# A change to a kernel

A Trainium2 kernel in Tile. Each change is traced through the code before it is run; then its result is given, and at the end why.

## The inputs

From the reference program:

~~~python
D_MODEL = 1024
BATCH = 1
SEQ = 512
DEPTH = 2
N_MEM = 256
NORM_EPS = 1e-6
NEG_INF = -1e30
ATTN_BLOCK = 128
LRU_WIDTH = 1024
LRU_BLOCKS = 16
LRU_BLOCK_DIM = LRU_WIDTH // LRU_BLOCKS
CONV_WIDTH = 4
LRU_C = 8.0
LRU_A_MIN = 0.9
LRU_A_MAX = 0.999
DIL_GROUPS = ((128, 1), (512, 4), (2048, 16))
DIL_HEADS = 4
DIL_HEAD_DIM = 128
DIL_WIDTH = DIL_HEADS * DIL_HEAD_DIM
DIL_QKV = len(DIL_GROUPS) * DIL_WIDTH
MEM_HEADS = 4
MEM_HEAD_DIM = 64
MEM_WIDTH = MEM_HEADS * MEM_HEAD_DIM
NSA_HEADS = 16
NSA_KV_GROUPS = 2
NSA_HEADS_PER_GROUP = NSA_HEADS // NSA_KV_GROUPS
NSA_HEAD_DIM = 64
NSA_WIDTH = NSA_HEADS * NSA_HEAD_DIM
NSA_KV = NSA_KV_GROUPS * NSA_HEAD_DIM
CMP_BLOCK = 32
CMP_STRIDE = 16
SLC_BLOCK = 64
SLC_TOP_N = 8
WIN_SIZE = 512
PHI_HIDDEN = 256
SEL_FORCE = 1e6
N_EVEN = (DEPTH + 1) // 2
N_ODD = DEPTH // 2
HAWK_IN_SPLITS = (LRU_WIDTH, LRU_WIDTH, DIL_QKV, DIL_QKV, DIL_QKV, DIL_WIDTH, MEM_WIDTH, MEM_WIDTH)
HAWK_IN = sum(HAWK_IN_SPLITS)
MEM_LEN = 256
def setup_inputs(seed=0):
    out = dict(first_inputs(seed))
    for name, value in second_inputs(seed + 1).items():
        if name != "x":
            out[name + "_2"] = value
    return out
def setup_inputs(seed=0):
    import zlib
    import numpy as np
    out = dict(_drawn_inputs(seed))
    spreads = {}
    factors = {'hawk_norm': 5.693,
     'hawk_gate_a_b': 8.0,
     'hawk_gate_x_b': 8.0,
     'hawk_mem_norm': 8.0,
     'nsa_norm': 7.273,
     'nsa_pe_k': 8.0,
     'nsa_pe_v': 2.949,
     'nsa_mem_norm': 8.0,
     'mem_2': 3.609,
     'lambda_q1_2': 4.649,
     'lambda_k1_2': 4.924,
     'lambda_q2_2': 8.0,
     'lambda_k2_2': 6.804,
     'diff_subln_g_2': 38.924,
     'w_mem_kv_2': 3.529,
     'w_br_mem_2': 3.528,
     'router_bias_2': 6.895}
    for name, (base, spread) in spreads.items():
        noise = np.random.default_rng([zlib.crc32(name.encode()), seed]).standard_normal(out[name].shape)
        drawn = base * np.exp(spread * noise) if base else spread * noise
        out[name] = __import__('jax').numpy.asarray(drawn.astype(out[name].dtype))
    for name, factor in factors.items():
        out[name] = (out[name] * factor).astype(out[name].dtype)
    return out
~~~

## The kernel

This version passes the check below. Parts that the changes do not touch are left out, as marked.

~~~python
import math
from contextlib import ExitStack, contextmanager
import concourse.bass as bass
import concourse.tile as tile
from concourse import mybir
from concourse.masks import make_identity
F32 = mybir.dt.float32
F32R = mybir.dt.float32r
BF16 = mybir.dt.bfloat16
I32 = mybir.dt.int32
AF = mybir.ActivationFunctionType
OP = mybir.AluOpType
AX = mybir.AxisListType
PSUM = bass.MemoryType.PSUM
DRAM = bass.MemoryType.DRAM
P = 128
T = 512
D = 1024
# ... lines 19 to 28 left out
ALPHA = 4.0 ** 0.25
N_OV = 7
RAW = 6, 2
ORDER = (0, 2, 1, 2, 0, 2, 2, 1, 2, 0, 2, 1)
SLOTS = (16 + N_OV) * P
T2 = (26, 30, 45, 26)
def slopes(n):
    return [float(2.0 ** (-8.0 * (i + 1) / n)) for i in range(n)]
class K:
    def __init__(self, tc, I, es):
        self.tc, self.nc, self.I = tc, tc.nc, I
        pool = lambda name, bufs=1, **kw: es.enter_context(tc.tile_pool(name=name, bufs=bufs, **kw))
# ... lines 41 to 47 stand in the diff
        old = getattr(self, "ph", None), getattr(self, "pp", None), getattr(self, "bufs", None)
        self.bufs = {"t2": t2, "e": e, "r": r, "pj": pj, "ps": ps, "pt": pt, "po": po}
        with self.tc.tile_pool(name=name, bufs=1) as self.ph:
            with self.tc.tile_pool(name=name + "p", bufs=1, space=PSUM) as self.pp:
                yield
        self.ph, self.pp, self.bufs = old
    def t2(self, dt=F32, name="t"):
        return self.ph.tile([P, 512], dt, name=name, tag="t2", bufs=self.bufs["t2"])
    def rt(self, name="r", dt=F32):
# ... lines 57 to 62 left out
    def x2(self):
        return [self.t2(F32, "x") for _ in range(2)]
    def small(self, shape, dt=F32, name="s", bufs=3):
        return self.ph.tile([P] + list(shape), dt, name=name, tag=name, bufs=bufs)
    def pj(self, name="pj"):
        return self.pp.tile([P, 512], F32, name=name, tag="pj", bufs=self.bufs["pj"])
    def ps(self, name="ps"):
        return self.pp.tile([P, 512], F32, name=name, tag="ps", bufs=self.bufs["ps"])
    def pt(self, name="pt"):
        return self.pp.tile([P, 512], F32, name=name, tag="pt", bufs=self.bufs["pt"])
    def po(self, name="po"):
        return self.pp.tile([P, 512], F32, name=name, tag="po", bufs=self.bufs["po"])
    def hi(self, out, src, scale=1.0, bias=None):
        if bias is not None or not isinstance(scale, float):
            self.nc.scalar.activation(out, src, AF.Identity, bias=0.0 if bias is None else bias, scale=scale)
        elif scale == 1.0:
            self.nc.scalar.copy(out, src)
        else:
            self.nc.scalar.activation(out, src, AF.Copy, scale=scale)
    def lo(self, out, src, h, scale=1.0):
        if isinstance(scale, float) and scale == 1.0:
            self.nc.vector.tensor_tensor(out, src, h.bitcast(F32), op=OP.subtract)
        else:
            self.nc.vector.scalar_tensor_tensor(out, src, scale, h.bitcast(F32), op0=OP.mult, op1=OP.subtract)
    def split(self, src, scale=1.0, name="y"):
        h, l = self.t2(F32R, name + "h"), self.t2(F32R, name + "l")
        n = src.shape[-1]
        self.hi(h[:, :n], src, scale)
        self.lo(l[:, :n], src, h[:, :n], scale)
        return h, l
    def chunk(self, pieces, kt=4):
        raw = self.wp.tile([P, 4, 256], F32, name="wr", tag="wr", bufs=4)
        wh = self.wp.tile([P, 4, 256], F32R, name="wh", tag="wh", bufs=3)
        wl = self.wp.tile([P, 4, 256], F32R, name="wl", tag="wl", bufs=3)
        c = 0
        for ap in pieces:
            n = ap.shape[1]
            self.nc.sync.dma_start(raw[:, :kt, c:c + n], ap.rearrange("(k p) c -> p k c", p=P))
            c += n
        self.nc.scalar.copy(wh[:, :kt, :c], raw[:, :kt, :c])
        ins = self.nc.vector.tensor_tensor(wl[:, :kt, :c], raw[:, :kt, :c], wh[:, :kt, :c].bitcast(F32), op=OP.subtract)
        if self.later:
            with self.tc.issue_after(ins.ins):
                self.later.pop()()
        return wh, wl
    def wcols(self, W, c0, n=256, k0=0, kt=8):
        out = []
        for k in range(0, kt, 4):
            m = min(4, kt - k)
            r0 = (k0 + k) * P
            ws = W if isinstance(W, list) else [(W, c0, n)]
            h, l = self.chunk([w[r0:r0 + m * P, a:a + b] for w, a, b in ws], m)
            out += [(h[:, i], l[:, i]) for i in range(m)]
        return out
    def mm3(self, ps, a, b, first, last):
        mm = self.nc.tensor.matmul
        mm(ps, a[0], b[0], start=first, stop=False)
        mm(ps, a[0], b[1], start=False, stop=False)
        mm(ps, a[1], b[0], start=False, stop=last)
    def fm(self, w, x, n=512, cols=2):
        for j in range(cols):
            ps = self.pj()
            for k in range(len(w)):
# ... lines 126 to 135 stand in the diff
        for k in range(len(w)):
            for a, tok in enumerate(toks):
                d = ps[:, a * n:(a + 1) * n]
                end = k == len(w) - 1
                mm(d, tok(x[k][0]), w[k][0][:, :n], start=k == 0 and a == 0, stop=False, skip_group_check=True)
                mm(d, tok(x[k][0]), w[k][1][:, :n], start=False, stop=False, skip_group_check=True)
                mm(d, tok(x[k][1]), w[k][0][:, :n], start=False, stop=end, skip_group_check=True)
    def rsqrt(self, y, v, n):
        nc = self.nc
        t = self.small([16], name="rs")[:, :n]
# ... lines 146 to 155 left out
    def rms(self, x, eps=1e-6):
        nc = self.nc
        s = self.small([5], name="rms")
        out = self.x2()
# ... lines 160 to 162 left out
        nc.vector.tensor_scalar(s[:, 2:3], s[:, 2:3], 1.0 / D, eps, op0=OP.mult, op1=OP.add)
# ... lines 164 to 167 left out
    def features(self, xs, i0, out, g=None, b=None):
        nc = self.nc
        c = slice(i0 * P, (i0 + 2) * P)
        for k in range(0, 8, 2):
            ps = self.pt()
            for u in range(2):
                f = (k + u) % 4 * P
                for a in range(2):
                    nc.tensor.transpose(ps[:, (2 * u + a) * P:(2 * u + a + 1) * P], xs[a][k // 4][:, f:f + P], self.ident)
            for u in range(2):
                if len(out) < 8:
                    out.append(self.xt())
# ... lines 180 to 182 left out
                if b is not None:
                    t = self.t2(F32, "xb")[:, :256]
                    nc.vector.tensor_scalar(t, src, gk, b[:, k + u:k + u + 1], op0=OP.mult, op1=OP.add)
                    self.hi(h, t)
                    self.lo(l, t, h)
                else:
                    self.hi(h, src, gk)
                    self.lo(l, src, h, gk)
    def load_x(self, src, i):
        x = self.x2()
# ... lines 193 to 195 left out
    def constants(self):
        nc, I, cp = self.nc, self.I, self.cp
        self.ident = cp.tile([P, P], F32, name="ident")
        make_identity(nc, self.ident)
# ... lines 200 to 206 left out
        for r in rows:
            src = self.ph.tile([P, P], F32, name=f"vrow{len(self.vec)}")
            n = 0
            for name, a, m in r:
                ap = I[name]
                flat = bass.AP(tensor=ap.tensor, offset=ap.offset + a * P, ap=[[P, m], [1, P]])
# ... lines 213 to 215 left out
            nc.tensor.transpose(ps[:, :n], src[:n], self.ident[:n, :n])
# ... lines 217 to 234 left out
    def mem_x(self, name, gain, halves=None, pair=None):
        nc = self.nc
        def own():
            t = self.t2(F32R, "mx")
            return t[:, :256], t[:, 256:]
        pair = pair or own
        xs = []
        for i in range(2):
            m = (halves or self.x2)()
            for h in range(2):
                nc.sync.dma_start(m[h], self.I[name][0, i * P:(i + 1) * P, h * 512:(h + 1) * 512])
            xs.append(m if gain is None else self.rms(m))
        out = []
        for k in range(8):
            ps = self.pt()
            for i in range(2):
                nc.tensor.transpose(ps[:, i * P:(i + 1) * P], xs[i][k // 4][:, k % 4 * P:(k % 4 + 1) * P], self.ident)
            h, l = pair()
            g = 1.0 if gain is None else gain[:, k:k + 1]
            self.hi(h, ps[:, :256], g)
            self.lo(l, ps[:, :256], h, g)
            out.append((h, l))
        return out
    def mem_kv(self, x, W, hd):
# ... lines 259 to 261 left out
        for c in range(0, kw, 256):
# ... lines 263 to 265 left out
            for j, ps in enumerate(self.fm(w, x, n=256)):
                if hd == 128:
                    self.hi(h[j], ps[:, :256])
                    self.lo(l[j], ps[:, :256], h[j])
# ... lines 270 to 280 left out
        for c in range(0, kw, 256):
            w = self.wcols(W, kw + c)
            ps = self.pj()
            self.tm2(w, x, [lambda v, i=i: v[:, i * P:(i + 1) * P] for i in range(2)], ps)
            for i in range(2):
                nc.scalar.copy(vs[i][:, c:c + 256], ps[:, i * 256:(i + 1) * 256])
        return khs, kls, vs
    def dup(self, ps, hs, ls):
        for a in range(2):
            src = ps[a * 64:(a + 1) * 64]
            for b in range(2):
                self.hi(hs[a][b * 64:(b + 1) * 64], src)
            for b in range(2):
                self.lo(ls[a][b * 64:(b + 1) * 64], src, hs[a][a * 64:(a + 1) * 64])
    def qstack(self, ps, scale, n=512):
        out = []
        for a in range(2):
            q = self.t2(F32R, "q2")
            src = ps[a * 64:(a + 1) * 64, :n]
            hh = q[a * 64:(a + 1) * 64, :n]
            sc = scale[a] if isinstance(scale, list) else scale
            self.hi(hh, src, sc)
            self.lo(q[(1 - a) * 64:(2 - a) * 64, :n], src, hh, sc)
            out.append(q)
        return out
    def scores(self, ps, q, kh, kl, i, n):
        mm = self.nc.tensor.matmul
        c = slice(i * P, (i + 1) * P)
# ... lines 309 to 315 left out
    def softmax_neg(self, e, ps, bias, m, l, scale=1.0):
        nc = self.nc
        nc.vector.tensor_tensor_reduce(out=e, in0=ps, in1=bias, scale=scale, scalar=3e38, op0=OP.add, op1=OP.min,
                                       accum_out=m)
        nc.scalar.activation(e, e, AF.Exp, scale=-1.0, bias=m, accum_out=l)
    def mem_attn(self, q, kv, hd, h, po, half):
# ... lines 322 to 324 left out
        s = self.small([12], name="ms")
# ... lines 326 to 339 left out
        for j in range(2):
            pt = self.pt()
            for i in range(4):
                nc.tensor.transpose(pt[:, i * P:(i + 1) * P], e[:, i * 256 + j * P:i * 256 + (j + 1) * P], self.ident)
            t = self.t2(F32, "pT")
            nc.scalar.copy(t, pt)
            pts.append(t)
        for j in range(2):
            nc.tensor.matmul(po, vs[j][:, h * hd:(h + 1) * hd], pts[j], start=j == 0, stop=j == 1)
    def silu2(self, ps, n=512):
        nc = self.nc
        t = self.t2(F32, "sz")[:, :n]
        nc.scalar.activation(t, ps, AF.Tanh, scale=0.5)
        nc.vector.scalar_tensor_tensor(t, t, 1.0, ps, op0=OP.add, op1=OP.mult)
        return t
    def out_proj(self, y, W, k0, xs):
        nc = self.nc
        for c in range(0, D, 256):
            w = self.wcols(W, c, k0=k0, kt=len(y))
            for i in range(0, 4, 2):
                ps = self.pj()
# ... lines 361 to 382 left out
    def hawk(self, x, after, prep):
        nc, I = self.nc, self.I
        W = I["hawk_w_in"][0]
# ... lines 386 to 412 left out
        xs = [self.load_x(I["x"][0], i) for i in range(4)]
# ... lines 414 to 476 left out
    def dilated(self, W, x, sp, sl, nscale, dx, d1, d2):
        nc = self.nc
        st = [self.small([4, 2, 2], name=f"st{g}") for g in range(3)]
# ... lines 480 to 598 left out
        for ps in self.fm(self.wcols(W, c0), x):
# ... lines 600 to 611 left out
        nc, I = self.nc, self.I
        X = []
        for name, ps in (("nsa_pe_k", psk), ("nsa_pe_v", psv)):
# ... lines 615 to 625 left out
    def compress(self, X, out):
        nc, I = self.nc, self.I
        ph = self.pj()
        w1 = {}
        for c in range(4):
            for b, name in enumerate(("nsa_phi_k_w1", "nsa_phi_v_w1")):
                raw = self.wp.tile([P, 4, 256], F32, name="wr", tag="wr", bufs=4)
# ... lines 633 to 641 left out
        pt = self.pt()
        for k in range(2):
            nc.tensor.transpose(pt[:, k * P:(k + 1) * P], h[:, k * P:(k + 1) * P], self.ident)
        hT = self.t2(F32, "hT")
# ... lines 646 to 665 left out
    def nsa(self, x, src, kv, after, prep):
        nc, I, cp = self.nc, self.I, self.ph
        W = I["nsa_w_in"][0]
# ... lines 669 to 679 left out
        for b, ps in enumerate(self.fm(w, x)):
# ... lines 681 to 691 left out
        ps = next(self.fm(self.wcols(W, 1792, 128), x, cols=1))
        gl = self.t2(F32, "gl")
        nc.vector.tensor_copy(gl[:48], ps[:48])
        pt = self.pt()
# ... lines 696 to 733 left out
        xs = [self.load_x(src, i) for i in range(4)]
# ... lines 735 to 738 left out
        for j, ps in enumerate(self.fm(self.wcols(W, c * 256), x)):
            qs += self.qstack(ps, [-0.125 / sl[c * 4 + 2 * j + a] for a in range(2)])
            yield
        for ps in self.fm(self.wcols(W, 1840 + c * 256), x):
# ... lines 743 to 746 left out
    def nsa_head(self, c, a, q, sz, pair, env, yf):
# ... lines 748 to 756 left out
        st = self.small([2, 2, 4], name="nst")
        es = [self.et("ne") for _ in range(2)]
        for i in range(4):
# ... lines 760 to 762 left out
            lo = 32 if i == 3 else 0
# ... lines 764 to 816 left out
        pt = self.pt()
# ... lines 818 to 826 left out
    def rope_tables(self):
# ... lines 828 to 834 left out
        for j, f in enumerate(INV_FREQ):
# ... lines 836 to 858 left out
        for j, name in enumerate(("lambda_q1_2", "lambda_k1_2", "lambda_q2_2", "lambda_k2_2")):
            ap = self.I[name]
            nc.sync.dma_start(lq[:, j], bass.AP(tensor=ap.tensor, offset=ap.offset, ap=[[0, P], [1, P]]))
# ... lines 862 to 873 left out
    def rope(self, ps, ip, outs):
# ... lines 875 to 877 left out
        a, b = self.t2(F32, "ro"), self.t2(F32, "rp")
# ... lines 879 to 887 left out
        else:
            for i, o in enumerate(outs):
                v = lambda t: t[:, i * 256:(i + 1) * 256].rearrange("p (h d) -> p h d", h=4)[:, :, None, :].to_broadcast([P, 4, 2, 64])
                nc.vector.tensor_tensor(o.rearrange("p (h u d) -> p h u d", h=4, u=2), v(a), v(b), op=OP.add)
    def diff_proj(self, x, W, c, out):
        nc = self.nc
        def tok(w, ip):
            ps = self.pj()
            self.tm2(w, x, [lambda u, i=i: u[:, i * P:(i + 1) * P] for i in (2 * ip, 2 * ip + 1)], ps)
            return ps
        w = self.wcols(W, 1024 + c * 256)
        kr, qr = [], []
        for ip in range(2):
            t = [self.t2(F32, "kr") for _ in range(2)]
            self.rope(tok(w, ip), ip, t)
            kr += t
            yield
        w = self.wcols(W, c * 256)
        for ip in range(2):
            t = self.t2(F32, "qr")
            self.rope(tok(w, ip), ip, [t])
            qr.append(t)
            if ip == 0:
                ks = []
                for hh in range(4):
                    pt = self.pt()
                    for i in range(4):
                        nc.tensor.transpose(pt[:, i * P:(i + 1) * P], kr[i][:, hh * P:(hh + 1) * P], self.ident)
                    ks.append(self.split(pt, 1.0, "k"))
            yield
        w = self.wcols(W, 2048 + c * 256)
        vt, qs = [], []
        for ip in range(2):
            ps = tok(w, ip)
            v = self.t2(F32, "bv")
            nc.scalar.copy(v, ps)
            vt.append(v.rearrange("p (b c) -> p b c", b=2))
            if ip == 0:
                for pair in range(2):
                    pt = self.pt()
                    for i in range(4):
                        nc.tensor.transpose(pt[:, i * P:(i + 1) * P],
                                            qr[i // 2][:, (i % 2) * 256 + pair * P:(i % 2) * 256 + (pair + 1) * P], self.ident)
                    qs += self.qstack(pt, -0.125)
            else:
                out.append((qs, ks, vt))
            yield
    def diff_head(self, l, b, qkv, gs, ya):
# ... lines 936 to 938 left out
        st = self.small([2, 2, 4], name="dst")
        es = [self.et("be") for _ in range(2)]
        for i in range(4):
            n = (i + 1) * P
            m = max(256, n)
            for u in range(2):
# ... lines 945 to 947 left out
                self.softmax_neg(es[u][:, off[i]:off[i] + n], ps[:, :n], self.cm[:, 384 - i * P:384 - i * P + n],
                                 st[:, 0, u, i:i + 1], st[:, 1, u, i:i + 1])
        nc.vector.reciprocal(st[:, 1], st[:, 1])
        nc.vector.tensor_scalar(st[:, 1, 1], st[:, 1, 1], self.nlam[:, l:l + 1], None, op0=OP.mult)
        for i in range(4):
            o = slice(off[i], off[i] + (i + 1) * P)
            nc.vector.tensor_scalar(es[1][:, o], es[1][:, o], st[:, 1, 1, i:i + 1], None, op0=OP.mult)
            nc.vector.scalar_tensor_tensor(es[0][:, o], es[0][:, o], st[:, 1, 0, i:i + 1], es[1][:, o],
                                           op0=OP.mult, op1=OP.add)
        yield
        pts = {}
        for grp in ((0,), (1, 3), (2,)):
            pt = self.pt()
            t = self.t2(F32, "pT")
            o = 0
            for j in grp:
                for i in range(j, 4):
                    nc.tensor.transpose(pt[:, o:o + P], es[0][:, off[i] + j * P:off[i] + (j + 1) * P], self.ident)
                    pts[j, i] = t[:, o:o + P]
                    o += P
            nc.scalar.copy(t[:, :o], pt[:, :o])
# ... lines 969 to 973 left out
        ss = self.small([2, 4], name="ss")
        on = self.t2(F32, "on")
# ... lines 976 to 983 left out
        yield
        pt = self.pt()
        for i in range(4):
            nc.tensor.transpose(pt[:, i * P:(i + 1) * P], on[:, i * P:(i + 1) * P], self.ident)
        t = self.t2(F32, "yt")
        self.hi(t, pt, gs)
        ya.append(t)
    def diff_attn(self, l, x, W, fill):
        gs = self.small([1], name="gs", bufs=1)
# ... lines 993 to 1005 left out
    def conv_branch(self, l, x, W):
# ... lines 1007 to 1009 left out
        for c in range(2):
            us = []
            for ps in self.fm(self.wcols(W, 4096 + c * 256), x):
                u = self.t2(F32, "cu")
                nc.scalar.copy(u, ps)
                us.append(u)
            vs = []
            for j, ps in enumerate(self.fm(self.wcols(W, 3584 + c * 256), x)):
# ... lines 1018 to 1026 left out
                vs.append(v)
            for j, ps in enumerate(self.fm(self.wcols(W, 3072 + c * 256), x)):
                nc.vector.tensor_tensor(vs[j], vs[j], ps, op=OP.mult)
                y.append(self.split(vs[j]))
        return y
    def mem_branch2(self, kv, x, W):
        y = []
        for c in range(2):
            qs = [self.split(ps, float(128 ** -0.5), "q") for ps in self.fm(self.wcols(W, 4608 + c * 256), x)]
            for a in range(2):
                po = self.po()
                self.mem_attn(qs[a], kv, 128, 2 * c + a, po, 0)
                y.append(self.split(po))
        return y
    def gated(self, y, wb, gates, m):
        nc = self.nc
        for c in range(4):
            ts = gates(c)
            for j, ps in enumerate(self.fm(self.wcols(wb, c * 256, kt=len(y)), y)):
                t = ts[j]
                nc.vector.scalar_tensor_tensor(t, t, 1.0, ps, op0=OP.add, op1=OP.mult)
                if len(m) <= 2 * c + j:
                    m.append(t)
                else:
                    nc.vector.tensor_tensor(m[2 * c + j], m[2 * c + j], t, op=OP.add)
    def gates(self, b, c, x, W, ts):
        for ps in self.fm(self.wcols(W, 5120 + b * D + c * 256), x):
            t = self.t2(F32, "gt")
            self.nc.scalar.activation(t, ps, AF.Tanh, scale=0.5)
            ts.append(t)
            yield ts
# ... lines 1058 to 1070 stand in the diff
    def normal(self, r, st, vector=0):
        for h in range(2):
            if vector:
                self.nc.vector.tensor_scalar(r[h], r[h], st[0], st[1], op0=OP.subtract, op1=OP.mult)
            else:
                self.nc.scalar.activation(r[h], r[h], AF.Identity, scale=st[1], bias=st[2])
    def affine(self, out, n, gb, mul, add):
        for h in range(2):
            mul.tensor_tensor(out[h], n[h], gb[0][h], op=OP.mult)
            add.tensor_tensor(out[h], out[h], gb[1][h], op=OP.add)
    def bcast(self, ap, l=0):
        ts = []
        for h in range(2):
            t = self.t2(F32, "bc")
            self.nc.sync.dma_start(t, bass.AP(tensor=ap.tensor, offset=ap.offset + l * D + h * 512, ap=[[0, P], [1, 512]]))
            ts.append(t)
        return ts
    def block(self, l, x, src, kv, finish):
        nc, I = self.nc, self.I
        W = I["w_in_2"][l]
        halves = lambda t: [t[:, :512], t[:, 512:]]
        vec = lambda name: self.vec[name, 0][:, l * 8:(l + 1) * 8]
        with self.phase(f"mix{l}", t2=T2[2], e=4):
# ... lines 1094 to 1100 left out
            ya = [self.split(t) for t in ya]
# ... lines 1102 to 1106 left out
            mg = [self.split(t, 0.5) for t in m]
            gb = [self.bcast(I["ln1_g_2"], l), self.bcast(I["ln1_b_2"], l)]
            xs = [self.load_x(src, i) for i in range(4)]
# ... lines 1110 to 1113 left out
            self.out_pairs(mg, I["w_out_2"][l], 0, xs, ALPHA, lambda i: self.after_mix(l, xs, i, gb, pl, x1))
            rt = self.route(pl)
            kv = self.mem_kv(mx, I["w_mem_kv_2"][1], 128) if l == 0 else None
        with self.phase(f"moe{l}", t2=T2[3], pj=5, ps=0, pt=3, po=0):
            gb = [self.bcast(I["ln2_g_2"], l), self.bcast(I["ln2_b_2"], l)]
            f = self.moe(l, x1, rt)
# ... lines 1120 to 1122 left out
    def after_mix(self, l, xs, i0, gb, pl, x1):
        nc = self.nc
        vec = lambda name: self.vec[name, 0][:, l * 8:(l + 1) * 8]
        st = [self.ln_stats(xs[i0 + a]) for a in range(2)]
        yield
        for a in range(2):
            self.normal(xs[i0 + a], st[a], a)
        yield
        self.logits(xs[i0:i0 + 2], vec("ln1_g_2"), vec("ln1_b_2"), pl, i0)
        yield
        for a in range(2):
            t = self.x2()
            self.affine(t, xs[i0 + a], gb, nc.gpsimd, nc.gpsimd)
            h, lo = [self.wp.tile([P, D], F32R, name="x1", tag="xt", bufs=8) for _ in range(2)]
            for u in range(2):
                o = slice(u * 512, (u + 1) * 512)
                self.hi(h[:, o], t[u])
                self.lo(lo[:, o], t[u], h[:, o])
            x1[i0 + a] = h, lo
    def moe_constants(self):
# ... lines 1143 to 1149 left out
        self.ov = cp.tile([P, N_OV], F32, name="ov")
        nc.gpsimd.iota(self.ov, pattern=[[1, N_OV]], base=0, channel_multiplier=0, allow_small_or_imprecise_dtypes=True)
# ... lines 1152 to 1157 left out
        nc.gpsimd.memset(self.one16, 1.0)
        self.rb = cp.tile([P, 16], F32, name="rb")
        ap = self.I["router_bias_2"]
        nc.sync.dma_start(self.rb, bass.AP(tensor=ap.tensor, offset=ap.offset, ap=[[0, P], [1, 16]]))
        self.wrt = cp.tile([P, 8, 16], F32, name="wrt")
        nc.sync.dma_start(self.wrt, self.I["w_router_2"].rearrange("(k p) e -> p k e", p=P))
        self.yd = self.dp.tile([SLOTS, D], F32, name="yd")
    def clear_slots(self):
# ... lines 1166 to 1172 stand in the diff
        nc = self.nc
        bc = lambda u: u[:, :, None].to_broadcast([P, 4, 16])
        nc.vector.tensor_reduce(mx, v, axis=AX.X, op=OP.max)
        nc.vector.tensor_tensor(t, v, bc(mx), op=OP.is_equal)
        nc.vector.tensor_tensor(t, t, self.rev[:, None, :].to_broadcast([P, 4, 16]), op=OP.mult)
        m2 = self.small([4], name="fm2")
        nc.vector.tensor_reduce(m2, t, axis=AX.X, op=OP.max)
        nc.vector.tensor_tensor(oh, t, bc(m2), op=OP.is_equal)
    def logits(self, n, g, b, pl, i0):
        nc = self.nc
        xr = []
        for k in range(0, 8, 2):
            pt = self.pt()
            for u in range(2):
                for a in range(2):
                    f = (k + u) % 4 * P
                    nc.tensor.transpose(pt[:, (2 * u + a) * P:(2 * u + a + 1) * P], n[a][(k + u) // 4][:, f:f + P], self.ident)
            t = self.t2(F32, "xr")
            for u in range(2):
                if u:
                    nc.scalar.activation(t[:, 256:], pt[:, 256:], AF.Identity, scale=g[:, k + 1:k + 2], bias=b[:, k + 1:k + 2])
                else:
                    nc.vector.tensor_scalar(t[:, :256], pt[:, :256], g[:, k:k + 1], b[:, k:k + 1], op0=OP.mult, op1=OP.add)
            xr.append(t)
# ... lines 1197 to 1201 left out
    def route(self, pl):
        nc = self.nc
        tt = nc.vector.tensor_tensor
        keep = lambda shape, dt, name: self.wp.tile([P] + shape, dt, name=name, tag=name, bufs=1)
        sc, a, oh1, oh2, sm = [self.small([4, 16], name=f"rt{j}", bufs=1) for j in range(5)]
        q = self.small([4, 4], name="rq", bufs=1)
        bc = lambda v: v[:, :, None].to_broadcast([P, 4, 16])
        v4 = lambda t: t.rearrange("p i (g e) -> p i g e", g=4)
        tt(sc, pl[:, :64].rearrange("p (i e) -> p i e", i=4), self.rb[:, None, :].to_broadcast([P, 4, 16]), op=OP.add)
        self.first_max(sc, oh1, a, q[:, 0])
        tt(sc, sc, bc(q[:, 0]), op=OP.subtract)
        nc.scalar.activation(sc, sc, AF.Exp)
        gm = self.small([4, 4], name="rg", bufs=1)
        nc.vector.tensor_reduce(gm, v4(oh1), axis=AX.X, op=OP.max)
        nc.vector.scalar_tensor_tensor(v4(sm), v4(sc), 1.0, gm[:, :, :, None].to_broadcast([P, 4, 4, 4]), op0=OP.add,
                                       op1=OP.mult)
        nc.vector.scalar_tensor_tensor(sm, oh1, -4.0, sm, op0=OP.mult, op1=OP.add)
        self.first_max(sm, oh2, a, q[:, 1])
        sel = self.small([4, 16], BF16, name="rsel", bufs=1)
        tt(sel, oh1, oh2, op=OP.add)
# ... lines 1222 to 1226 left out
        rank = keep([4, 16], F32, "rank")
        p4 = pp[:, :64].rearrange("p (i e) -> p i e", i=4)
        nc.vector.scalar_tensor_tensor(rank, p4, 1.0, sel, op0=OP.add, op1=OP.mult)
        pos = self.small([4, 16], name="rpos", bufs=1)
        nc.vector.tensor_copy(pos, p4)
        pc = self.po()
        for i in range(4):
            nc.tensor.matmul(pc[:, :16], self.ones, sel[:, i], start=i == 0, stop=i == 3)
        cnt = self.small([4, 16], name="rc", bufs=1)
        nc.vector.tensor_copy(cnt[:, 0], pc[:, :16])
        wv = keep([2, 4], F32, "rw")
        tt(a, oh2, sc, op=OP.mult)
# ... lines 1239 to 1244 stand in the diff
        for lim in (256.5, 384.5):
            nc.vector.tensor_scalar(inc, cnt[:, 0], lim, None, op0=OP.is_gt)
            tt(nov, nov, inc, op=OP.add)
        nc.vector.tensor_tensor_scan(out=inc, data0=self.one16, data1=nov, initial=0.0, op0=OP.mult, op1=OP.add)
        tt(bse, inc, nov, op=OP.subtract)
        nc.vector.tensor_scalar(bse, bse, 128.0, 15.0 * 128.0, op0=OP.mult, op1=OP.add)
        tt(bse, bse, self.e128, op=OP.subtract)
        nc.vector.tensor_scalar(a, pos, 127.5, None, op0=OP.is_gt)
        tt(a, a, bse[:, None, :].to_broadcast([P, 4, 16]), op=OP.mult)
        tt(pos, pos, a, op=OP.add)
        tt(pos, pos, self.e128[:, None, :].to_broadcast([P, 4, 16]), op=OP.add)
        slot, slotf = keep([4, 2], I32, "rslot"), keep([2, 4], F32, "rslotf")
        for j, oh in enumerate((oh1, oh2)):
# ... lines 1258 to 1263 stand in the diff
        nc.vector.tensor_reduce(ebf[:, :N_OV], eb, axis=AX.X, op=OP.add)
        nc.vector.tensor_scalar(ebf[:, :N_OV], ebf[:, :N_OV], 15.0, None, op0=OP.min)
# ... lines 1266 to 1294 stand in the diff
            pt = self.pt()
            for u in range(2):
                f = slice((k + u) * P, (k + u + 1) * P)
                for i in range(4):
# ... lines 1299 to 1305 stand in the diff
        oh = self.f4(F32R, "oh").rearrange("p (i a s) -> p i a s", i=4, a=2)
        for a in range(2):
            for i in range(4):
                eng.tensor_scalar(oh[:, i, a], self.iota, rank[:, i, e + a:e + a + 1], None, op0=OP.is_equal)
        return oh.rearrange("p i a s -> p i (a s)")
# ... lines 1311 to 1360 stand in the diff
        with tc.If(nov > 0):
            with tc.For_i(0, nov, 1) as b:
# ... lines 1363 to 1377 stand in the diff
                g = self.f4(F32, "yg")
# ... lines 1379 to 1389 stand in the diff
        lam = self.vec["hawk_lambda", 0]
        s = self.ph.tile([P, 5, 8], F32, name="sp")
        a, z, z2, acc, out = [s[:, i] for i in range(5)]
        nc.scalar.activation(a, lam, AF.Abs)
        nc.scalar.activation(a, a, AF.Exp, scale=-1.0)
        nc.vector.tensor_scalar(z, a, 2.0, None, op0=OP.add)
        nc.vector.reciprocal(z, z)
        nc.vector.tensor_tensor(z, z, a, op=OP.mult)
# ... lines 1398 to 1407 left out
def body(tc, I, out, stop=None):
    with ExitStack() as es:
# ... lines 1410 to 1413 left out
        def feed(xs, x, gain, i):
            n = [k.rms(t) for t in xs[i:i + 2]]
            yield n
            k.features(n, i, x, gain)
            yield n
        def after_hawk(x):
            def after(xs, i):
                for a in range(2):
                    k.put(out[0] if stop == "hawk" else mid[0], i + a, xs[i + a])
                return feed(xs, x, vec("nsa_norm"), i)
            return after
        def after_nsa(x):
            def after(xs, i):
                if stop in ("nsa", "nsa1"):
                    for a in range(2):
                        k.put(out[0], i + a, xs[i + a])
                    return
                for n in feed(xs, x, vec("final_norm"), i):
                    yield
                for a in range(2):
                    for h in range(2):
                        nc.gpsimd.tensor_tensor(n[a][h], n[a][h], fg[h], op=OP.mult)
                    k.put(mid[1], i + a, n[a])
            return after
# ... lines 1438 to 1444 stand in the diff
                    k.put(out[0] if stop == "ln1" else mid[2], i + a, f[i + a])
            return after
# ... lines 1447 to 1453 stand in the diff
                else:
                    for h in range(2):
                        nc.vector.scalar_tensor_tensor(t[h], t[h], st[0], gb[0][h], op0=OP.subtract, op1=OP.mult)
                        nc.vector.scalar_tensor_tensor(t[h], t[h], st[1], gb[1][h], op0=OP.mult, op1=OP.add)
                k.put(out[0], i + a, t)
        src = mid[0]
        x = []
        if stop and stop.endswith("1"):
            src = I["hawk_out"][0]
            with k.phase("pre", t2=40, e=2, r=2):
# ... lines 1464 to 1468 left out
                xs = [k.load_x(src, i) for i in range(4)]
                for i in range(0, 4, 2):
                    n = [k.rms(t) for t in xs[i:i + 2]] if stop == "nsa1" else xs[i:i + 2]
# ... lines 1472 to 1476 left out
        else:
            with k.phase("hawk", t2=T2[0], e=4, r=11):
                xs = [k.load_x(I["x"][0], i) for i in range(4)]
                k.constants()
                for i in range(0, 4, 2):
                    for _ in feed(xs, x, vec("hawk_norm"), i):
                        pass
                x2 = []
                half = lambda: [k.rt("ml") for _ in range(2)]
                def pair():
                    t = k.rt("mx", F32R)
                    return t[:, :256], t[:, 256:]
                mx = k.hawk(x, after_hawk(x2), lambda: k.mem_x("mem", vec("nsa_mem_norm"), half, pair))
# ... lines 1490 to 1492 left out
                x = x2
        if stop == "first1":
            src1 = src
        else:
            with k.phase("nsa", t2=T2[1], e=5, r=6):
                fg = k.bcast(I["final_norm"])
                x2 = []
                half = lambda: [k.rt("ml") for _ in range(2)]
# ... lines 1501 to 1507 left out
                mx = k.nsa(x, src, kv, after_nsa(x2), lambda: k.mem_x("mem_2", None, half, pair))
# ... lines 1509 to 1512 left out
                x = x2
        for l in range(2):
            x2 = []
            kv = k.block(l, x, src1, kv, final if l else between(x2))
# ... lines 1517 to 1519 left out
            x = x2
def kernel(**inputs):
    import numpy as np
    import concourse.bacc as bacc
    from concourse.bass_utils import run_bass_kernel_spmd
    nc = bacc.Bacc("TRN2", target_bir_lowering=False, num_devices=1)
    arrays, I = {}, {}
    for name, v in inputs.items():
        a = np.ascontiguousarray(v)
        arrays["in_" + name] = a
        I[name] = nc.dram_tensor("in_" + name, a.shape, mybir.dt.from_np(a.dtype), kind="ExternalInput").ap()
# ... lines 1531 to 1535 left out
~~~

## The check

Each version is built for the chip and then run in the instruction-level simulator with its race detector on. The run must end, and the outputs must be finite and agree with the reference within bounds. A version can fail by a data race, a semaphore race, a deadlock, NaN or inf, wrong values, a read of memory that it has not written, or a refusal by the build. The simulator fills memory that was never written with NaN and refuses most reads of bytes that still belong to an earlier tile. Tile gives a tile its slot at its first write; tiles of one tag take their slots in the order in which the code first writes them, while other ready work may be reordered; a deadlock over slots is found when the kernel is built.

## Change 1, to the kernel above

~~~diff
--- before.py
+++ after.py
@@ -41,7 +41,7 @@
         self.cp = pool("const")
         self.wp = pool("work")
         self.dp = pool("dram", space=DRAM)
-        self.n = 0
+        self.n = self.m = 0
         self.later = []
     @contextmanager
     def phase(self, name, t2, e=0, r=0, pj=3, ps=2, pt=2, po=1):
@@ -126,10 +126,10 @@
                 self.mm3(ps[:, :n], [v[:, j * P:(j + 1) * P] for v in w[k]], [v[:, :n] for v in x[k]],
                          k == 0, k == len(w) - 1)
             yield ps
-    def tm(self, w, x, tok, ps):
-        n = ps.shape[-1]
-        for k in range(len(w)):
-            self.mm3(ps, [tok(v) for v in x[k]], [v[:, :n] for v in w[k]], k == 0, k == len(w) - 1)
+    def tm(self, w, x, ps):
+        n = len(x)
+        for k, wk in enumerate(w):
+            self.mm3(ps, x[k], wk, k == 0, k == n - 1)
     def tm2(self, w, x, toks, ps):
         n = ps.shape[-1] // len(toks)
         mm = self.nc.tensor.matmul
@@ -1058,13 +1058,13 @@
     def gate_fill(self, x, W, ts):
         for c in range(4):
             yield from self.gates(0, c, x, W, ts)
-    def ln_stats(self, r):
+    def ln_stats(self, r, eps=1e-5):
         nc = self.nc
         s = self.small([20], name="ln")
         for h in range(2):
             nc.vector.bn_stats(s[:, h * 6:(h + 1) * 6], r[h])
         nc.vector.bn_aggr(s[:, 12:14], s[:, 0:12].rearrange("p (h c) -> p h c", h=2))
-        nc.vector.tensor_scalar(s[:, 14:15], s[:, 13:14], 1e-5, None, op0=OP.add)
+        nc.vector.tensor_scalar(s[:, 14:15], s[:, 13:14], eps, None, op0=OP.add)
         self.rsqrt(s[:, 15:16], s[:, 14:15], 1)
         nc.vector.scalar_tensor_tensor(s[:, 16:17], s[:, 12:13], -1.0, s[:, 15:16], op0=OP.mult, op1=OP.mult)
         return s[:, 12:13], s[:, 15:16], s[:, 16:17]
@@ -1166,7 +1166,7 @@
         nc = self.nc
         z = self.rt("zero")
         nc.gpsimd.memset(z, 0.0)
-        blocks = [self.yd[i * P:(i + 1) * P] for i in range(16, 16 + N_OV)]
+        blocks = [self.yd[i * P:(i + 1) * P] for i in range(15, 16 + N_OV)]
         self.later = [lambda d=d: nc.gpsimd.dma_start(d.rearrange("p (h c) -> p h c", h=2),
                                                       z[:, None, :].to_broadcast([P, 2, 512])) for d in blocks]
     def first_max(self, v, oh, t, mx):
@@ -1239,6 +1239,7 @@
         nc.vector.tensor_reduce(wv[:, 1], a, axis=AX.X, op=OP.add)
         nc.vector.tensor_scalar(wv[:, 0], wv[:, 1], 1.0, None, op0=OP.add)
         nc.vector.reciprocal(wv[:, 0], wv[:, 0])
+        nc.vector.tensor_scalar(wv[:, 0], wv[:, 0], 1.0 / ALPHA, None, op0=OP.mult)
         tt(wv[:, 1], wv[:, 1], wv[:, 0], op=OP.mult)
         nov, inc, bse = cnt[:, 1], cnt[:, 2], cnt[:, 3]
         nc.vector.tensor_scalar(nov, cnt[:, 0], 128.5, None, op0=OP.is_gt)
@@ -1258,6 +1259,10 @@
             tt(a, oh, pos, op=OP.mult)
             nc.vector.tensor_reduce(slotf[:, j], a, axis=AX.X, op=OP.add)
             nc.vector.tensor_copy(slot[:, :, j], slotf[:, j])
+        wl, w1 = keep([4], F32, "rwl"), self.small([4], name="rw1", bufs=1)
+        tt(wl, oh1[:, :, 15], wv[:, 0], op=OP.mult)
+        tt(w1, oh2[:, :, 15], wv[:, 1], op=OP.mult)
+        tt(wl, wl, w1, op=OP.add)
         eb = self.small([N_OV, 16], name="reb", bufs=1)
         tt(eb, inc[:, None, :].to_broadcast([P, N_OV, 16]), self.ov[:, :, None].to_broadcast([P, N_OV, 16]), op=OP.is_le)
         ebf = self.small([8], name="rebf", bufs=1)
@@ -1266,29 +1271,39 @@
         nc.vector.tensor_copy(ebf[:, 7:8], inc[:, 15:16])
         ovi = keep([8], I32, "rovi")
         nc.vector.tensor_copy(ovi, ebf)
-        return slot, slotf, rank, wv, ovi
-    def wrows(self, ap, kt):
+        return slot, slotf, rank, wv, wl, ovi
+    def wload(self, ap, kt, wide=False):
         out = []
         for k in range(0, kt, 2):
             self.n += 1
-            if self.n % 5 in (0, 2):
+            if wide:
+                raw = self.f4(F32, "wf").rearrange("p (k c) -> p k c", k=2)
+            elif self.n % 5 in (0, 2):
                 raw = self.wp.tile([P, 2, 512], F32, name="wr", tag="wr", bufs=4)
             else:
                 raw = self.ph.tile([P, 2, 512], F32, name="mr", tag="mr", bufs=RAW[0])
-            if self.n % 2:
+            self.nc.sync.dma_start(raw, ap[k * P:(k + 2) * P].rearrange("(k p) c -> p k c", p=P))
+            out.append(raw)
+        return out
+    def wsplit(self, raws):
+        for raw in raws:
+            self.m += 1
+            if self.m % 2:
                 wh = self.wp.tile([P, 2, 512], F32R, name="wh", tag="wh", bufs=3)
                 wl = self.wp.tile([P, 2, 512], F32R, name="wl", tag="wl", bufs=3)
             else:
                 wh = self.ph.tile([P, 2, 512], F32R, name="mh", tag="mh", bufs=RAW[1])
                 wl = self.ph.tile([P, 2, 512], F32R, name="ml", tag="ml", bufs=RAW[1])
-            self.nc.sync.dma_start(raw, ap[k * P:(k + 2) * P].rearrange("(k p) c -> p k c", p=P))
             self.nc.scalar.copy(wh, raw)
             self.nc.vector.tensor_tensor(wl, raw, wh.bitcast(F32), op=OP.subtract)
-            out += [(wh[:, i], wl[:, i]) for i in range(2)]
-        return out
+            for i in range(2):
+                yield wh[:, i], wl[:, i]
+    def wrows(self, ap, kt, wide=False):
+        for k in range(0, kt, 2):
+            yield from self.wsplit(self.wload(ap[k * P:], 2, wide))
     def f4(self, dt=F32R, name="f4"):
         return self.ph.tile([P, D], dt, name=name, tag="f4", bufs=6)
-    def expert_in(self, xs, oh, n):
+    def expert_in(self, xs, oh, n, wide=False):
         nc = self.nc
         xT = []
         for k in range(0, 8, 2):
@@ -1299,7 +1314,13 @@
                     for part in range(2):
                         nc.tensor.matmul(pt[:, u * n:(u + 1) * n], xs[i][part][:, f], oh[:, i], start=i == 0 and part == 0,
                                          stop=i == 3 and part == 1)
-            h, lo = self.split(pt[:, :2 * n], 1.0, "xg")
+            if wide:
+                w = self.f4(F32R, "xg")
+                h, lo = w[:, :512], w[:, 512:]
+                self.hi(h[:, :2 * n], pt[:, :2 * n])
+                self.lo(lo[:, :2 * n], pt[:, :2 * n], h[:, :2 * n])
+            else:
+                h, lo = self.split(pt[:, :2 * n], 1.0, "xg")
             xT += [(h[:, u * n:(u + 1) * n], lo[:, u * n:(u + 1) * n]) for u in range(2)]
         return xT
     def expert_slots(self, rank, e, eng):
@@ -1311,50 +1332,64 @@
     def expert_up(self, xT, wg, wu):
         nc = self.nc
         pg, pu = self.pj(), self.pj()
-        whole = lambda v: v
-        self.tm(self.wrows(wg, 8), xT, whole, pg)
+        self.tm(wg, xT, pg)
         hs = self.t2(F32, "hs")
         nc.scalar.activation(hs, pg, AF.Silu)
-        self.tm(self.wrows(wu, 8), xT, whole, pu)
+        self.tm(wu, xT, pu)
         nc.vector.tensor_tensor(hs, hs, pu, op=OP.mult)
         pt = self.pt()
         for k in range(4):
             self.last_pe = nc.tensor.transpose(pt[:, k * P:(k + 1) * P], hs[:, k * P:(k + 1) * P], self.ident)
         h, lo = self.split(pt, 1.0, "h")
         return [(h[:, k * P:(k + 1) * P], lo[:, k * P:(k + 1) * P]) for k in range(4)]
-    def expert_down(self, hT, wd, yrow):
+    def expert_down(self, hT, wd, yrow, wide=False):
         nc = self.nc
         for c in range(2):
             py = self.pj()
-            self.tm(self.wrows(wd[:, c * 512:(c + 1) * 512], 4), hT, lambda v: v, py)
+            self.tm(self.wrows(wd[:, c * 512:(c + 1) * 512], 4, wide), hT, py)
             yo = self.t2(F32, "yo")
             nc.scalar.copy(yo, py)
             nc.scalar.dma_start(yrow[:, c * 512:(c + 1) * 512], yo)
     def moe(self, l, xs, rt):
         nc, I, tc = self.nc, self.I, self.tc
-        slot, slotf, rank, wv, ovi = rt
+        slot, slotf, rank, wv, wl, ovi = rt
         W = [I[n][l] for n in ("w_exp_gate_2", "w_exp_up_2", "w_exp_down_2")]
-        xT = self.expert_in(xs, self.expert_slots(rank, 0, nc.vector), 256)
+        oh = self.expert_slots(rank, 0, nc.vector)
+        xT = self.expert_in(xs, oh, 256)
         hT = None
-        for e in range(16):
-            if e % 2 == 0:
-                nx = self.expert_in(xs, self.expert_slots(rank, e + 2, nc.gpsimd), 256) if e < 14 else None
+        f = []
+        for e in range(15):
+            if e % 2 == 0 and e < 14:
+                oh = self.expert_slots(rank, e + 2, nc.gpsimd)
+                nx = self.expert_in(xs, oh, 256)
             o = e % 2 * P
-            h2 = self.expert_up([[v[:, o:o + P] for v in t] for t in xT], W[0][e], W[1][e])
+            h2 = self.expert_up([[v[:, o:o + P] for v in t] for t in xT], self.wrows(W[0][e], 8), self.wrows(W[1][e], 8))
+            if e == 13:
+                after = self.last_pe
+            if e == 14:
+                for i in range(4):
+                    with tc.issue_after(after.ins):
+                        f.append(self.x2())
+                        for h in range(2):
+                            o = slice(h * 512, (h + 1) * 512)
+                            nc.gpsimd.tensor_tensor(f[i][h], xs[i][0][:, o].bitcast(F32), xs[i][1][:, o].bitcast(F32), op=OP.add)
             if e:
                 self.expert_down(hT, W[2][e - 1], self.yd[(e - 1) * P:e * P])
             hT = h2
             if e % 2:
                 xT = nx
-        self.expert_down(hT, W[2][15], self.yd[15 * P:16 * P])
-        f = []
+        self.expert_down(hT, W[2][14], self.yd[14 * P:15 * P])
+        wg, wu = self.wload(W[0][15], 8), self.wload(W[1][15], 8)
+        pt = self.pt()
         for i in range(4):
-            with tc.issue_after(self.last_pe.ins):
-                f.append(self.x2())
-                for h in range(2):
-                    o = slice(h * 512, (h + 1) * 512)
-                    nc.gpsimd.tensor_tensor(f[i][h], xs[i][0][:, o].bitcast(F32), xs[i][1][:, o].bitcast(F32), op=OP.add)
-                    nc.scalar.activation(f[i][h], f[i][h], AF.Copy, scale=ALPHA)
+            nc.tensor.transpose(pt[:, i * P:(i + 1) * P], oh[:, i, P:].bitcast(F32), self.ident)
+        ct = self.t2(F32R, "ct")
+        nc.scalar.copy(ct, pt)
+        pw = self.pt()
+        for i in range(4):
+            nc.tensor.matmul(pw[:, :1], oh[:, i, P:].bitcast(F32), wl[:, i:i + 1], start=i == 0, stop=i == 3)
+        ws = self.small([1], name="ws", bufs=1)
+        nc.vector.tensor_copy(ws, pw[:, :1])
         cur = self.small([P], name="cur", bufs=1)
         nc.vector.tensor_scalar(cur, self.iota, 16.0 * P - 1.0, None, op0=OP.add)
         nov = nc.values_load(ovi[0:1, 7:8], min_val=0, max_val=N_OV)
@@ -1363,15 +1398,16 @@
                 ev = nc.values_load(ovi[0:1, bass.ds(b, 1)], engines=[mybir.EngineType.SP], min_val=0, max_val=15)
                 row = b * P + 16 * P
                 we = [w[bass.ds(ev, 1)].rearrange("o k c -> (o k) c") for w in W]
-                oh = self.f4(F32R, "oh").rearrange("p (i a s) -> p i a s", i=4, a=2)
+                ob = self.f4(F32R, "oh").rearrange("p (i a s) -> p i a s", i=4, a=2)
                 for i in range(4):
-                    nc.vector.tensor_scalar(oh[:, i, 1], cur, slotf[:, 0, i:i + 1], None, op0=OP.is_equal)
-                    nc.vector.scalar_tensor_tensor(oh[:, i, 0], cur, slotf[:, 1, i:i + 1], oh[:, i, 1].bitcast(F32),
+                    nc.vector.tensor_scalar(ob[:, i, 1], cur, slotf[:, 0, i:i + 1], None, op0=OP.is_equal)
+                    nc.vector.scalar_tensor_tensor(ob[:, i, 0], cur, slotf[:, 1, i:i + 1], ob[:, i, 1].bitcast(F32),
                                                    op0=OP.is_equal, op1=OP.add)
                 nc.vector.tensor_scalar(cur, cur, float(P), None, op0=OP.add)
-                xT = self.expert_in(xs, oh.rearrange("p i a s -> p i (a s)"), 256)
-                xT = [[v[:, :P] for v in t] for t in xT]
-                self.expert_down(self.expert_up(xT, we[0], we[1]), we[2], self.yd[bass.ds(row, P)])
+                xo = self.expert_in(xs, ob.rearrange("p i a s -> p i (a s)"), 256, True)
+                xo = [[v[:, :P] for v in t] for t in xo]
+                self.expert_down(self.expert_up(xo, self.wrows(we[0], 8, True), self.wrows(we[1], 8, True)), we[2],
+                                 self.yd[bass.ds(row, P)], True)
         gs = []
         for i in range(4):
             for j in range(2):
@@ -1379,11 +1415,24 @@
                 nc.gpsimd.indirect_dma_start(out=g, out_offset=None, in_=self.yd,
                                              in_offset=bass.IndirectOffsetOnAxis(ap=slot[:, i, j:j + 1], axis=0))
                 gs.append(g)
+        hT = self.expert_up([[v[:, P:] for v in t] for t in xT], self.wsplit(wg), self.wsplit(wu))
         for i in range(4):
             for j in range(2):
                 for h in range(2):
                     nc.vector.scalar_tensor_tensor(f[i][h], gs[2 * i + j][:, h * 512:(h + 1) * 512], wv[:, j, i:i + 1],
                                                    f[i][h], op0=OP.mult, op1=OP.add)
+        y = []
+        for c in range(2):
+            py = self.pj()
+            self.tm(self.wrows(W[2][15][:, c * 512:(c + 1) * 512], 4), hT, py)
+            y.append(self.split(py, ws, "yl"))
+        for p in range(0, 4, 2):
+            for h in range(2):
+                for i in range(p, p + 2):
+                    ps = self.pj()
+                    for part in range(2):
+                        nc.tensor.matmul(ps, ct[:, i * P:(i + 1) * P], y[h][part], start=part == 0, stop=part == 1)
+                    nc.vector.tensor_tensor(f[i][h], f[i][h], ps, op=OP.add)
         return f
     def softplus_neg(self):
         nc = self.nc
@@ -1438,7 +1487,7 @@
         def between(x):
             def after(f, i, gb, g, b):
                 for t in f[i:i + 2]:
-                    k.normal(t, k.ln_stats(t))
+                    k.normal(t, k.ln_stats(t, 1e-5 / ALPHA ** 2))
                 k.features(f[i:i + 2], i, x, g, b)
                 for a in range(2):
                     k.affine(f[i + a], f[i + a], gb, nc.gpsimd, nc.gpsimd)
@@ -1447,7 +1496,7 @@
         def final(f, i, gb, g, b):
             for a in range(2):
                 t = f[i + a]
-                st = k.ln_stats(t)
+                st = k.ln_stats(t, 1e-5 / ALPHA ** 2)
                 if i + a < 3:
                     k.normal(t, st)
                     k.affine(t, t, gb, nc.vector, nc.gpsimd)
~~~

### Trace

1. Hunks in order.
 - `self.m`: a second trace-time counter.
 - `tm`: drops `tok` and takes `w` as any iterable; the stop flag comes from `len(x)`.
 - `ln_stats`: gains `eps`.
 - `clear_slots`: zeroes `yd` blocks 15..22, eight DMAs instead of seven.
 - `route`: scales `wv` by 1/ALPHA; new `wl` (work pool, tag `rwl`) and `w1` (phase, `rw1`); returns six items.
 - `wrows`: split into `wload`, which returns a list, and `wsplit`; `wsplit` and `wrows` are generators; `wide` puts raw tiles in tag `f4`.
 - `expert_in`: `wide` puts `xg` in `f4`.
 - `expert_up`/`expert_down`: take iterables or `wide`.
 - `moe`: 15 experts go through `yd`; expert 15 is computed after the overflow loop and scattered by matmul; `f` is made at e == 14; new `ct`, `pw`, `ws`.
 - `between`/`final`: eps is 1e-5/ALPHA².

2. Does the lazy `tm` keep its accumulation right? `for k, wk in enumerate(w): self.mm3(ps, x[k], wk, k == 0, k == n - 1)`. With eight `xT` entries `wrows(..., 8)` yields 4 raws × 2 = 8 pairs; stop falls at k = 7. `hT` has four entries against `wrows(..., 4)`: 2 × 2 = 4, stop at k = 3. Weight slices are [128, 512] and `ps` is one 512-wide bank. `wrows` slices `ap[k * P:]` and `wload` takes rows 0..255 of that, the same rows as before. Printed calls to `tm` all use the new signature; callers in omitted lines are not visible.

3. Algebra of ALPHA. Formerly f = ALPHA·x + s, now f = x + s/ALPHA. Variance shrinks by ALPHA², so eps 1e-5/ALPHA² gives the same normalised value. `wv[:, 0]` is scaled before `tt(wv[:, 1], wv[:, 1], wv[:, 0])`, so both weights are scaled once. `wl` is formed later from the scaled `wv`. The `after_mix` call keeps 1e-5, as its input is still on the old scale.

4. Who writes `yd` block 15 now? Gathers still read rows of block 15 for expert 15's first 128 tokens. `range(15, 16 + N_OV)` zeroes it, and no later expert writes it: the last static one is `self.yd[14 * P:15 * P]`, and overflow rows begin at 16·P. The zeros therefore hold for both layers. `self.later.pop()` takes from the end, so block 15 is the eighth pop. Where `clear_slots` is called is left out; one pop happens per `chunk`, and eight chunks are only four full-depth `wcols` calls, while the hawk, nsa and mix phases each make many. Zero contribution, not NaN, reaches `f`.

5. Is expert 15's contribution counted exactly once? At e = 12, `expert_slots(rank, 14, ...)` sets `oh` to experts 14 and 15; no later `oh` overwrites it, since the loop's tile is `ob`. `oh[:, i, P:]` is expert 15. Its columns match ranks in `iota`, which starts at 1 by `cur = iota + 16·P − 1`, so ranks 1..128 match. Tokens past 128 match nothing and go to overflow rows with `wv`. `pw` sums one-hot × `wl`, the weight per slot; `ct` is [slot, token]; the last matmul yields token rows. Empty slots have zero input, silu(0)·0 = 0, and weight 0.

6. Operand legality. `pw` uses fp32 on both sides (`oh` bitcast, `wl` F32). `ct` and `y` are both F32R tiles written as F32R by copy, activation and vector ops. `split(py, ws, "yl")` reaches `activation` with an AP scale and then `scalar_tensor_tensor` with one PSUM tensor, one SBUF tensor and a [P, 1] scalar; the Trainium skill's limit of one PSUM tensor input is kept. GpSimd touches only SBUF in the moved `f` addition.

7. Raw slots: can eight held loads deadlock? Per layer `n` advances 15·8 + 14·4 + 4 = 180 before `wload`. Layer 0 takes n = 181..188: residues 2, 0, 2 at 182, 185, 187, so 3 of 4 `wr` and 5 of 6 `mr`. The loop body advances 12 and the last down 4, so 204 in all. Layer 1 takes 385..392: residues 0, 2, 0, 2 at 385, 387, 390, 392, so 4 of 4 `wr` and 4 of 6 `mr`. The loop body passes `True` everywhere, so it asks for neither tag. After the loop `wsplit(wg)` and `wsplit(wu)` release them before W[2][15]'s loads need them, e.g. n = 405 on `wr`.

8. Tag `f4`, six slots. Before the loop only `oh` is left, and its reads (transposes and `pw`) precede the loop. In the body: `ob` 1, `xg` 4, then `wf`. Even with `oh` counted that is 6, and `ob` frees once the `expert_in` matmuls end. With `xg` live there are 2 slots for `wf`; each is loaded, split and freed with no need of a later `wf`. After the loop eight `yg` share six slots; the seventh waits for the two accumulates of the first gather into `f`, which depend on `f`, `wv` and the first gather. Nothing in `expert_up` of expert 15 uses `f4`, so the wait ends.

9. Tag `t2`, 26 slots. At e = 12: `gb` 4, `xT` 8, `nx` 8, old and new `hT` 4, one or two for `hs` and `yo`: at most 26. At e = 14: `gb` 4, `xT` 8, `hT` 4, `f` 8 = 24, leaving two for `yo`; `f` takes the slots freed by pair 12/13. Across the loop: 4 + 8 + 8 + `ct` 1 = 21; the body needs `hs`, `h`, `l` and two `yo`, which is 5. In the tail: 21 + `hs` + 2 = 24, then `xT` frees and four `yl` fit. First-write order matches this sequence, so no slot waits on a later tile.

10. Split tags: `m` alternates `wh`/`wl` (3) and `mh`/`ml` (2). Each yields two pairs consumed at once by `mm3`, so it frees after its six matmuls. PSUM is pj 5 + pt 3 = 8 banks; `pt` and `pw` are copied out at once. The ten tail `pj` tiles rotate as split or added.

11. Ordering. `issue_after(after.ins)` names a TensorE instruction, and the block traces only GpSimd work; its data dependencies on `xs` remain, and `o` is overwritten only after its use in that iteration. `rwl` is single-buffered and rewritten by layer 1's route; its reader `pw` is a tracked access. Gathers after `yd` writes are tracked too.

12. Space: three small tiles are added; the total cannot be formed from the printed lines.

13. No failing place was found. The riskiest new access is the gather of block 15 without an expert write, closed by `range(15, 16 + N_OV)`; next is holding eight raw tiles over the loop, closed by `wide` and the counts in step 7. The forecast is a pass, with residual doubt on omitted callers and slot scheduling.

Verdict before the run: it passes the check (chance of passing: 83 in 100).

### Result

The version passed the check.

## Why change 1 passed

A near version deadlocked:

~~~text
DeadlockException: Deadlock detected!
Tile wh_18967 (needed by I-18853, BassTileConditionalBlock from kernel.py::1387) is waiting for a slot of tag 'wh' (without tag= or offset=, a tile's tag is its name) of pool 'work' (bufs=3); only 2 of that tag's slots are held (by wh_18800, wh_18812), but this control-flow block can't start until as many are free as its body uses.
If the tiles on a line above must be live at the same time, raise bufs= for their tag or give some of them another tag.
  line 1572, in kernel: with tile.TileContext(nc) as tc:
~~~

From that version to this one (the hunks that bear on the fault; 4 others are left out):

~~~diff
--- before.py
+++ after.py
@@ -1273,13 +1273,21 @@
         nc.vector.tensor_copy(ovi, ebf)
         return slot, slotf, rank, wv, wl, ovi
-    def wrows(self, ap, kt):
+    def wload(self, ap, kt, wide=False):
         out = []
         for k in range(0, kt, 2):
             self.n += 1
-            if self.n % 5 in (0, 2):
+            if wide:
+                raw = self.f4(F32, "wf").rearrange("p (k c) -> p k c", k=2)
+            elif self.n % 5 in (0, 2):
                 raw = self.wp.tile([P, 2, 512], F32, name="wr", tag="wr", bufs=4)
             else:
                 raw = self.ph.tile([P, 2, 512], F32, name="mr", tag="mr", bufs=RAW[0])
-            if self.n % 2:
+            self.nc.sync.dma_start(raw, ap[k * P:(k + 2) * P].rearrange("(k p) c -> p k c", p=P))
+            out.append(raw)
+        return out
+    def wsplit(self, raws):
+        for raw in raws:
+            self.m += 1
+            if self.m % 2:
                 wh = self.wp.tile([P, 2, 512], F32R, name="wh", tag="wh", bufs=3)
                 wl = self.wp.tile([P, 2, 512], F32R, name="wl", tag="wl", bufs=3)
@@ -1287,9 +1295,11 @@
                 wh = self.ph.tile([P, 2, 512], F32R, name="mh", tag="mh", bufs=RAW[1])
                 wl = self.ph.tile([P, 2, 512], F32R, name="ml", tag="ml", bufs=RAW[1])
-            self.nc.sync.dma_start(raw, ap[k * P:(k + 2) * P].rearrange("(k p) c -> p k c", p=P))
             self.nc.scalar.copy(wh, raw)
             self.nc.vector.tensor_tensor(wl, raw, wh.bitcast(F32), op=OP.subtract)
-            out += [(wh[:, i], wl[:, i]) for i in range(2)]
-        return out
+            for i in range(2):
+                yield wh[:, i], wl[:, i]
+    def wrows(self, ap, kt, wide=False):
+        for k in range(0, kt, 2):
+            yield from self.wsplit(self.wload(ap[k * P:], 2, wide))
     def f4(self, dt=F32R, name="f4"):
         return self.ph.tile([P, D], dt, name=name, tag="f4", bufs=6)
@@ -1334,9 +1343,9 @@
         h, lo = self.split(pt, 1.0, "h")
         return [(h[:, k * P:(k + 1) * P], lo[:, k * P:(k + 1) * P]) for k in range(4)]
-    def expert_down(self, hT, wd, yrow):
+    def expert_down(self, hT, wd, yrow, wide=False):
         nc = self.nc
         for c in range(2):
             py = self.pj()
-            self.tm(self.wrows(wd[:, c * 512:(c + 1) * 512], 4), hT, lambda v: v, py)
+            self.tm(self.wrows(wd[:, c * 512:(c + 1) * 512], 4, wide), hT, py)
             yo = self.t2(F32, "yo")
             nc.scalar.copy(yo, py)
@@ -1371,5 +1380,5 @@
                 xT = nx
         self.expert_down(hT, W[2][14], self.yd[14 * P:15 * P])
-        wg = self.wrows(W[0][15], 8)
+        wg, wu = self.wload(W[0][15], 8), self.wload(W[1][15], 8)
         pt = self.pt()
         for i in range(4):
@@ -1398,6 +1407,6 @@
                 xo = self.expert_in(xs, ob.rearrange("p i a s -> p i (a s)"), 256, True)
                 xo = [[v[:, :P] for v in t] for t in xo]
-                self.expert_down(self.expert_up(xo, self.wrows(we[0], 8), self.wrows(we[1], 8)), we[2],
-                                 self.yd[bass.ds(row, P)])
+                self.expert_down(self.expert_up(xo, self.wrows(we[0], 8, True), self.wrows(we[1], 8, True)), we[2],
+                                 self.yd[bass.ds(row, P)], True)
         gs = []
         for i in range(4):
@@ -1407,5 +1416,5 @@
                                              in_offset=bass.IndirectOffsetOnAxis(ap=slot[:, i, j:j + 1], axis=0))
                 gs.append(g)
-        hT = self.expert_up([[v[:, P:] for v in t] for t in xT], wg, self.wrows(W[1][15], 8))
+        hT = self.expert_up([[v[:, P:] for v in t] for t in xT], self.wsplit(wg), self.wsplit(wu))
         for i in range(4):
             for j in range(2):
~~~

The place closest to breaking is the weights of expert 15 kept alive across `with tc.If(nov > 0)`. The near version called `wg = self.wrows(W[0][15], 8)` before it. That loader split at once: four pieces, alternating by `self.n % 2`, so two sat in `wh` and two in `mh`, their readers placed after the block.

The message gives the deciding rule: the conditional block "can't start until as many are free as its body uses". Two of three `wh` slots were held (`wh_18800`, `wh_18812`) until matmuls that come after the block, which itself waited for the slots.

This version holds only unsplit data: `wg, wu = self.wload(W[0][15], 8), self.wload(W[1][15], 8)`. Those eight tiles sit in `wr` and `mr`: 3 and 5 in layer 0, 4 and 4 in layer 1, within 4 and 6. The body passes `True`, so its raw tiles come from `f4` and it asks for neither tag. `self.wsplit(wg)` and `self.wsplit(wu)` run after the block, so no `wh`, `wl`, `mh` or `ml` tile need outlive its start. `t2` also fits: 21 held plus 5 in the body is 26 of 26. `f4` is clear because `oh` is last read by the transposes and `pw` before the block.

On a chip. No chip run of this version is shown, and a pass in the simulator leaves that open.

The trace in hindsight. Step 7 decided it: its counts (181..188, 385..392, 3 and 4 `wr`, 5 and 4 `mr`) recount correctly, and it names the body's `True` as what avoids both tags. What it lacks is the message's rule that a control-flow block needs its slots free before it starts; step 8 checks `f4` as if tiles were granted one by one, "Even with `oh` counted that is 6", though `oh` is dead by then. Step 10 covers the split tags without asking what is held at the block's start, which is where the near version failed. Steps 2, 4 and 12 left callers, the place of `clear_slots` and the space total to omitted lines; the pass settles these for this build and simulator run.

To carry over. When tiles are loaded before a conditional block and read after it, count for every tag the body uses the slots still held at the block's start, since the builder wants the body's share free before the block begins.
